# A change to a kernel

A Trainium2 kernel in raw Bass. Each change is traced through the code before it is run; then its result is given, and at the end why.

## The inputs

From the reference program:

~~~python
D_MODEL = 1024
BATCH = 1
SEQ = 256
DEPTH = 2
HEAD_DIM = 64
A_Q_HEADS = 8
A_KV_HEADS = 2
A_BLOCK = 128
WINDOW = 128
ROPE_THETA = 10000.0
B_HEADS = 8
GRID_W = 64
NA_MAX_KH = 8
NA_KW = 16
NA_QBLOCK_W = 16
NA_SPAN_W = 2 * NA_KW
A_Q_DIM = A_Q_HEADS * HEAD_DIM
A_KV_DIM = A_KV_HEADS * HEAD_DIM
B_DIM = B_HEADS * HEAD_DIM
ATTN_IN = A_Q_DIM + 2 * A_KV_DIM + 3 * B_DIM
ATTN_OUT = A_Q_DIM + B_DIM
SSM_D_INNER = 2 * D_MODEL
SSM_HEAD_DIM = 64
SSM_HEADS = SSM_D_INNER // SSM_HEAD_DIM
SSM_GROUPS = 8
SSM_STATE = 128
SSM_CONV = 5
SSM_CHUNK = 128
SSM_CONV_DIM = SSM_D_INNER + 2 * SSM_GROUPS * SSM_STATE
SSM_IN = SSM_D_INNER + SSM_CONV_DIM + 2 * SSM_HEADS
D_FF = 4 * D_MODEL
DN_ALPHA = (2 * DEPTH) ** 0.25
DN_BETA = (8 * DEPTH) ** -0.25
LN_EPS = 1e-5
RMS_EPS = 1e-5
NEG_INF = -1e30
N_ATTN_LAYERS = (DEPTH + 1) // 2
N_SSM_LAYERS = DEPTH // 2
EPS = 1e-6
BLOCK_Q = 128
RET_HEADS = 4
RET_DK = 64
RET_DV = 128
RET_CHUNK = 128
FOX_HEADS = 4
FOX_DH = 128
MLA_HEADS = 4
def setup_inputs(seed=0):
    out = dict(first_inputs(seed))
    for name, value in second_inputs(seed + 1).items():
        if name != "x":
            out[name + "_2"] = value
    return out
def setup_inputs(seed=0):
    import zlib
    import numpy as np
    out = dict(_drawn_inputs(seed))
    spreads = {}
    factors = {'attn_sink': 8.0,
     'attn_rpb': 5.934,
     'ssm_conv_b': 3.34,
     'ssm_D': 3.925,
     'mla_q_norm_g_2': 8.0,
     'mla_kv_norm_g_2': 5.379,
     'gate_b_2': 8.0,
     'router_grp_b_2': 5.941,
     'router_exp_b_2': 8.0}
    for name, (base, spread) in spreads.items():
        noise = np.random.default_rng([zlib.crc32(name.encode()), seed]).standard_normal(out[name].shape)
        drawn = base * np.exp(spread * noise) if base else spread * noise
        out[name] = __import__('jax').numpy.asarray(drawn.astype(out[name].dtype))
    for name, factor in factors.items():
        out[name] = (out[name] * factor).astype(out[name].dtype)
    return out
~~~

## The kernel

This version passes the check below. Parts that the changes do not touch are left out, as marked.

~~~python
from contextlib import ExitStack
import numpy as np
import concourse.bass as bass
from concourse import mybir
F32 = mybir.dt.float32
I32 = mybir.dt.int32
ALU = mybir.AluOpType
ACT = mybir.ActivationFunctionType
AX = mybir.AxisListType.X
P = 128
T = 256
D = 1024
NEG = -1e30
NRING = 4
SLAB = 4096
# ... lines 16 to 26 left out
    def at(self, *key):
        if self.counting:
            return []
        return self.known[key]
class Counted:
    def then_inc(self, sem, n=1):
        return self
# ... lines 34 to 39 left out
class Engine:
# ... lines 41 to 45 left out
    def wait_ge(self, *events):
        need = {}
        for ev in events:
            for sem, value in ev if isinstance(ev, list) else [ev] if ev else []:
                need[sem] = max(need.get(sem, 0), value)
        for sem, value in need.items():
            if self.past.get(sem, 0) < value:
                self.past[sem] = value
                self.e.wait_ge(self.sems[sem], value)
    def then_inc(self, ins, *keys):
        self.n[self.sem] = self.n.get(self.sem, 0) + 1
        ins.then_inc(self.sems[self.sem], 1)
        ev = (self.sem, self.n[self.sem])
        for key in keys:
            self.board.put(key if isinstance(key, tuple) else (key,), ev)
        return ev
# ... lines 62 to 65 left out
        for key in keys:
            self.board.put(key if isinstance(key, tuple) else (key,), ev)
        return ev
    def mm(self, o, lhsT, rhs, start, stop):
        return self.e.matmul(o, lhsT=lhsT, rhs=rhs, start=start, stop=stop, skip_group_check=True)
    def act(self, o, i, func, bias=0.0, scale=1.0, acc=None):
        if acc is None:
            return self.e.activation(o, i, func, bias=bias, scale=scale)
        return self.e.activation(o, i, func, bias=bias, scale=scale, accum_out=acc)
    def ts(self, o, i, s1, s2, op0, op1=None):
        if s2 is None:
            return self.e.tensor_scalar(o, i, s1, None, op0)
        return self.e.tensor_scalar(o, i, s1, s2, op0, op1)
    def stt(self, o, i0, s, i1, op0, op1):
        return self.e.scalar_tensor_tensor(out=o, in0=i0, scalar=s, in1=i1, op0=op0, op1=op1)
    def tt(self, o, a, b, op):
        return self.e.tensor_tensor(o, a, b, op)
    def cp(self, o, i):
        if self.name == "act":
            return self.e.copy(o, i)
        return self.e.tensor_copy(o, i)
    def red(self, o, i, op):
        return self.e.tensor_reduce(o, i, AX, op)
    def recip(self, o, i):
        return self.e.reciprocal(o, i)
class Places:
# ... lines 92 to 98 left out
    def take(self, key, hold=False):
# ... lines 100 to 107 left out
    def drop(self, key):
        self.turn.append(self.home[key])
# ... lines 110 to 113 left out
        self.ap, self.size, self.pos = ap, size, 0
    def get(self, *shape):
        n = 1
        for s in shape:
            n *= s
        a = self.ap[:, self.pos:self.pos + n]
        self.pos += n
        assert self.pos <= self.size, (self.pos, self.size)
        if len(shape) == 2:
            a = a.rearrange("p (a b) -> p a b", a=shape[0])
        if len(shape) == 3:
            a = a.rearrange("p (a b c) -> p a b c", a=shape[0], b=shape[1])
        return a
def build(nc, d, out, consts):
    with ExitStack() as ctx:
        board = Board()
        at = board.at
        def sb(name, shape, dt=F32):
            return ctx.enter_context(nc.sbuf_tensor(name, shape, dt))
        psb = [ctx.enter_context(nc.psum_tensor(f"ps{i}", [P, 512], F32))[:, :] for i in range(8)]
        banks = Places(psb)
        ringt = sb("ring", [P, NRING * SLAB])
        X = sb("X", [P, 2, D])[:, :, :]
        XTGB = sb("XTGB", [P, SLAB])[:, :]
        XT = XTGB[:, 0:2048].rearrange("p (c t) -> p c t", c=8)
        GB = XTGB[:, 2048:SLAB].rearrange("p (a f) -> p a f", a=2)
        small = sb("small", [P, 512])[:, :]
        C = {}
# ... lines 142 to 147 left out
        ASZ = 32072
        TOP = ASZ - 3 * SLAB
        arena = Arena(sb("arena", [P, ASZ])[:, :], ASZ)
        arena.pos = ASZ - sum(consts[name] for name in FIRST)
# ... lines 152 to 164 left out
        for e in ("pe", "act", "dve", "pool"):
            for st in STAGES:
                sems[f"{e}_{st}"] = ctx.enter_context(nc.semaphore(f"s_{e}_{st}"))
# ... lines 168 to 178 left out
        def load(sp, key, src, kc, n, hold=False):
# ... lines 180 to 184 left out
        def slab(sp, key, name, off, kc, n, hold=False):
            load(sp, key, d[name][off:off + P * kc * n].rearrange("(p f) -> p f", p=P), kc, n, hold)
        def slabs_in_halves(sp, keys, name, offs, kc, n, by_chunk, sem):
            place = {}
            for h in range(2):
                for j, (key, off) in enumerate(zip(keys, offs)):
# ... lines 191 to 200 left out
                    else:
                        hs = slice(h * n // 2, (h + 1) * n // 2)
# ... lines 203 to 220 left out
        def bank(pe, *key, hold=False):
            i, was = banks.take(key, hold)
            if was is not None:
                pe.wait_ge(at("read", *was))
            return psb[i]
        def ps_of(*key):
            return banks.of(key)
        def bcast(src):
            return src.partition_broadcast(P)
        def gemm_t1(pe, key, s, n, t, ready=None, kcs=8, xt=XT, mid=None):
# ... lines 231 to 240 left out
        def gemm_t(pe, key, s, n, by_t=None, kcs=8, xt=XT):
            for t in range(2):
                gemm_t1(pe, key, s, n, t, by_t[t] if by_t else None, kcs, xt)
        def gemm_f(pe, key, s, nf, kcs=8, xt=XT, also=None, mid=None):
# ... lines 245 to 266 left out
        def turned(e, key, t, dst, n, done):
# ... lines 268 to 273 left out
        def keep_clock(pe, key, n):
            for i in range(n):
                ps = bank(pe, "idle", key, i)
                pe.then_inc(pe.mm(ps, C["ident"], C["tri"], True, True), ("read", "idle", key, i))
# ... lines 278 to 282 left out
        def rows_turned_act(act, n, t, g, b, *events):
            act.wait_ge(at("xt", n, t, 0), *events)
            for c in range(4):
                ins = act.act(XT[:, c, t * P:(t + 1) * P], ps_of("xt", n, t, 0)[:, c * P:(c + 1) * P], ACT.Identity,
                              scale=g[:, c:c + 1], bias=b[:, c:c + 1])
# ... lines 288 to 337 left out
        def rstd(pool, o, before, *done):
# ... lines 339 to 402 left out
        arena.pos = 0
# ... lines 404 to 439 left out
        def attn_pe(pe):
# ... lines 441 to 520 left out
            def between(what):
                for j in what:
                    if j < 10:
                        proj(j)
                    else:
                        out_a(j - 10)
# ... lines 527 to 543 left out
        def attn_act(act):
# ... lines 545 to 579 left out
            def between(what):
                for j in what:
                    if j < 10:
                        proj(j)
# ... lines 584 to 673 left out
        def ada_dve(v, l, n, acc, ab, between=None):
# ... lines 675 to 696 left out
        def ada_b_pool(pool, l, ab):
            rows = d["ada_b"][12 * l:12 * l + 12, :].rearrange("(r j) n -> j r n", j=4)
# ... lines 699 to 942 left out
        arena.pos = 0
# ... lines 944 to 955 left out
        dmod = [nc.dram_tensor(f"mod{l}", (12, 512), F32).ap() for l in range(2)]
        def keep_mod(pool, l):
            pool.wait_ge(at("modc", l))
            rows = dmod[l].rearrange("(r j) n -> j r n", j=4)
# ... lines 960 to 1000 left out
        arena.pos = 0
# ... lines 1002 to 1014 left out
        arena.pos = s_pos
# ... lines 1016 to 1082 left out
        def ssm_pe(pe):
            pe.stage("ssm")
            def turn_x(g):
                for t in range(2):
                    ps = bank(pe, "sx", t, g)
                    pe.wait_ge(at("xc", 2 * g), at("xc", 2 * g + 1))
                    for j in range(4):
                        ins = pe.e.transpose(ps[:, j * P:(j + 1) * P], xcT[:, 4 * g + j, t * P:(t + 1) * P], C["ident"])
                    pe.then_inc(ins, ("sx", t, g))
# ... lines 1092 to 1248 left out
        def ssm_dve(v):
# ... lines 1250 to 1299 left out
            def least(i):
# ... lines 1301 to 1357 left out
        arena.pos = 0
        C["dmask"] = arena.get(consts["dmask"])
        f_at = arena.pos
        arena.pos = SLAB
# ... lines 1362 to 1366 left out
        GATE = {2: arena.ap[:, ASZ - D:ASZ], 5: arena.get(D)}
# ... lines 1368 to 1370 left out
        arena.pos = xbase + 12 * T
# ... lines 1372 to 1383 left out
        arena.pos = xbase
        hX[1] = [arena.get(4, P) for _ in range(4)]
        arena.pos = TOP + 2 * SLAB
        hS[1] = [arena.get(4, T) for _ in range(3)]
        assert arena.pos <= ASZ - D
        rs2 = small[:, 60:62]
# ... lines 1390 to 1392 left out
        def rms_var(v, n, t):
            v.wait_ge(at("sq", n, t))
            v.then_inc(v.ts(rs2[:, t:t + 1], rs2[:, t:t + 1], 1.0 / D, 1e-6, ALU.mult, ALU.add), ("var", n, t))
        def rms_rows(e, n, t, hh, x, c0=0, c1=8):
# ... lines 1397 to 1484 left out
        arena.pos = xbase
# ... lines 1486 to 1498 left out
        arena.pos = after_misc
# ... lines 1500 to 1516 left out
        arena.pos = after_misc
# ... lines 1518 to 1524 left out
        arena.pos = keep
        m_bufs = att_bufs()
        arena.pos = max(att_end, arena.pos)
# ... lines 1528 to 1540 left out
        arena.pos = work
        mg = arena.get(8, T)
        sq_out = arena.ap[:, arena.pos:arena.pos + D]
        m_t = [arena.get(2, T) for _ in range(2)]
        m_o = [arena.get(512) for _ in range(2)]
# ... lines 1546 to 1627 left out
        def slab_results(v, l, k, r):
            c11, c12, c21, c22 = block_parts(l, k)
            done = block_done(l, k)
# ... lines 1631 to 1726 left out
        def branch_results(v, l, br, between):
            c = branch_parts(XT if br else mg)
            c11, c12, c21, c22 = c
            gate = branch_parts(gT[:, br * 8:br * 8 + 8, :])
# ... lines 1731 to 1784 left out
        def causal_pe(pe, l, br, h, what, v_, bufs):
# ... lines 1786 to 1793 left out
            else:
                ps = bank(pe, "cv", *k, h)
                pe.wait_ge(at("cpt", *k, h), at("v", *k))
                hs = slice(h * P, h * P + P)
# ... lines 1798 to 1847 left out
        def mix_pe(pe, l, nn):
# ... lines 1849 to 1865 left out
            ob = [bank(pe, "ro", l, t, hold=True) for t in range(2)]
            for i in range(2):
# ... lines 1868 to 1876 left out
                for h in (2 * i, 2 * i + 1):
                    gap(h)
                    s_ = r_s[h % 2]
                    hs = slice(h * P, h * P + P)
# ... lines 1881 to 1929 left out
            for t in range(2):
# ... lines 1931 to 1934 left out
                pe.then_inc(ins, ("qp", l, t), *([("free", ("wq", l))] if t else []))
# ... lines 1936 to 1944 left out
            for t in range(2):
# ... lines 1946 to 1948 left out
                pe.then_inc(ins, ("vm", l, t), *([("free", ("wkv", l))] if t else []))
# ... lines 1950 to 1980 left out
            ws = [weights(("ow", l, n)) for n in range(2)]
            ps = bank(pe, "rc", l)
            pe.wait_ge(at("rwg", l))
            pe.then_inc(pe.mm(ps[:, 0:36], C["ones"], rsum, True, True), ("rc", l))
# ... lines 1985 to 2022 stand in the diff
                s, r = divmod(n, 4)
                if r == 0:
                    slab_first(act, l, OF_GATE[s])
                elif s:
                    for j in ((0, 1), (2,), (3,))[r - 1]:
                        gate_out(4 * s - 4 + j)
            def gate_out(q):
                act.wait_ge(at("gsum", l, q // 4), at("hgb", l))
                act.then_inc(act.act(gT[:, q, :], gT[:, q, :], ACT.Tanh, bias=gb[:, q:q + 1], scale=0.5), ("gate", l, q))
            act.wait_ge(at("misc", l, 0))
            act.then_inc(act.cp(misc[:, 0, :], ps_of("misc", l, 0)[:, 0:452]), ("misc ready", l), ("read", "misc", l, 0))
            slab_first(act, l, 0)
            slab_first(act, l, 1)
            for t in range(2):
                turned(act, ("rqT", l), t, rqT, 2, ("rT", l))
# ... lines 2038 to 2052 left out
            for t in range(2):
                act.wait_ge(k)
                k = act.then_inc(act.act(sq_q, misc[:, t, 4:260], ACT.Square, acc=rs_q[:, t:t + 1]), ("mq sq", l))
            k = None
            for t in range(2):
                act.wait_ge(k)
                k = act.then_inc(act.act(sq_k, misc[:, t, 260:388], ACT.Square, acc=rs_k[:, t:t + 1]), ("mkv sq", l))
# ... lines 2060 to 2072 left out
            for h in range(0, 4, 2):
                act.wait_ge(at("qn", l, h))
                act.then_inc(act.act(qnT[:, h:h + 2, :], two(ps_of("qn", l, h)), ACT.Copy, scale=MS), ("mla ready", l),
                             ("read", "qn", l, h))
            act.wait_ge(at("kn", l, 0))
            act.then_inc(act.cp(knT[:, 0:2, :], two(ps_of("kn", l, 0))), ("mla ready", l), ("read", "kn", l, 0))
            act.wait_ge(at("vm", l, 0))
            act.then_inc(act.cp(vM[:, 0, :], ps_of("vm", l, 0)), ("v", 2, l), ("read", "vm", l, 0))
# ... lines 2081 to 2094 left out
                gate_out(q)
            for br in BR_BLOCKS:
                branch_first(act, l, br)
            x_turned(act, l, 0, 0)
            act.wait_ge(at("rows", nn + 1, 0))
# ... lines 2100 to 2109 stand in the diff
                gain_dve(v, 1)
            def gates(q):
                slab_results(v, l, OF_GATE[q // 4], q % 4)
                for k, part in SUMS.get(q, ()):
                    slab_sums(v, l, k, part)
            v.wait_ge(at("gate_b", l), at("XT", nn, 1))
            v.then_inc(v.ts(gb, gb, 0.5, None, ALU.mult), ("hgb", l))
            k = None
            v.wait_ge(at("rope2"))
            for t in range(2):
                if t:
                    x_sums(v, l, nn)
                    for part in range(3):
                        slab_sums(v, l, 0, part)
# ... lines 2124 to 2128 left out
            v.then_inc(v.cp(misc[:, 1, :], ps_of("misc", l, 1)[:, 0:452]), ("misc ready", l), ("read", "misc", l, 1))
# ... lines 2130 to 2159 left out
            v.then_inc(v.ts(rs8, mv8[:, :, 1], 1.0, 1e-6, ALU.mult, ALU.add), ("rvar", l))
# ... lines 2161 to 2238 left out
            v.then_inc(v.cp(knT[:, 2:4, :], two(ps_of("kn", l, 2))), ("mla ready", l), ("read", "kn", l, 2))
            v.wait_ge(at("vm", l, 1))
            v.then_inc(v.cp(vM[:, 1, :], ps_of("vm", l, 1)), ("v", 2, l), ("read", "vm", l, 1))
# ... lines 2242 to 2274 left out
            k = v.then_inc(v.stt(g, g, 1.0, rgain[:, l, :], ALU.add, ALU.mult))
            v.wait_ge(k)
            v.then_inc(v.tt(rwg, rw, g.unsqueeze(2).to_broadcast([P, 8, 36]), ALU.mult), ("rwg", l))
            k = v.then_inc(v.tt(rws, rw, rcol[l][:, 0, :].unsqueeze(2).to_broadcast([P, 8, 36]), ALU.mult))
            v.wait_ge(k)
            v.then_inc(v.red(rsum, rws.rearrange("p c e -> p e c"), ALU.add), ("rwg", l))
            for fp in range(4):
                m_, t_ = mg[:, 2 * fp:2 * fp + 2, :], m_t[fp % 2]
                g_ = gT[:, 16 + 2 * fp:18 + 2 * fp, :]
                v.wait_ge(at("br", l, 2, fp), at("gate", l, 16 + 2 * fp), at("gate", l, 17 + 2 * fp))
                k = v.then_inc(v.stt(t_, g_, 1.0, two(ps_of("br", l, 2, fp)), ALU.add, ALU.mult), ("read", "br", l, 2, fp))
                v.wait_ge(k, at("mg 1", l, fp // 2 * 2), at("mg 1", l, fp // 2 * 2 + 1))
                v.then_inc(v.tt(m_, m_, t_, ALU.add), ("mg", l, fp), ("free", ("extra", l)))
            v.wait_ge(at("MOD", l, 2))
            v.wait_ge(at("rc", l), at("router_b"))
            v.then_inc(v.tt(rbias[:, l, :], rbias[:, l, :], ps_of("rc", l)[:, 0:36], ALU.add), ("rbias", l), ("read", "rc", l))
# ... lines 2291 to 2316 stand in the diff
            if l:
                gate_rows(pool, 1, 2, at("free", last_over_gate[0]))
                gate_rows(pool, 1, 5, at("xy ready", 0, NP - 1, 1))
                pool.wait_ge(at("free", last_over_mask[0]))
                pool.landed(pool.e.dma_start(C["dmask"], d["const_dmask"]), "dmask", ("dmask", 1))
# ... lines 2322 to 2326 left out
            rstd(pool, rs8, at("rvar", l), ("rrstd", l))
            pool.wait_ge(at("yT", l, 0))
            pool.landed(pool.e.dma_start(fbb, bcast(d["fox_fb"][l:l + 1, :])), "fox_fb", ("fox_fb", l))
            rstd(pool, rs_q, at("mq var", l), ("mq rstd", l))
            rstd(pool, rs_k, at("mkv var", l), ("mkv rstd", l))
            rms_pool(pool, nn + 1)
        arena.pos = xbase + 2 * SLAB
        cw = arena.get(2, 2, 32)
        code, wc = cw[:, :, 0, :], cw[:, :, 1, :]
        mgm = arena.get(2, 36)
        msk, gm = mgm[:, :, 0:32], mgm[:, :, 32:36]
        gcode = arena.get(2, 4)
        lg = arena.get(2, 36)
        m1, sel = arena.get(2, 8), arena.get(2, 8)
        pg, pgs = arena.get(2, P), arena.get(2, P)
        pgt = arena.get(T)
        cs = arena.get(2, 8)
        psel = arena.get(P)
        pw = arena.get(P)
        pwt2 = arena.get(2 * P)
        pwt = [pwt2[:, k * P:(k + 1) * P] for k in range(2)]
        xr = arena.get(D)
        xg = arena.get(8, P)
        xr_q = xr.rearrange("p (c q) -> p c q", c=8)
        x_s = x_h = arena.get(512)
        x_y = arena.get(D)
        x_ht_at = arena.pos
        x_ht = arena.get(4, P)
        assert arena.pos <= TOP
# ... lines 2356 to 2361 stand in the diff
        ptok = {NP - 2: pg.rearrange("p t s -> p (t s)"), NP - 1: pwt2}
        def general_views():
            w1, w3, w2 = slots[0:3]
            return (w1.rearrange("p (c n) -> p c n", c=8), w3.rearrange("p (c n) -> p c n", c=8),
                    w2.rearrange("p (c n) -> p c n", c=4))
# ... lines 2367 to 2381 left out
        def general_pe(pe, l):
            w1v, w3v, w2v = general_views()
            pe.wait_ge(at("gen rows", l))
# ... lines 2385 to 2505 left out
        def moe_pool(pool, l, nn):
            pool.stage(f"moe{l}")
            pool.wait_ge(at("rows", nn - 1, 0), at("rows", nn - 1, 1))
            pool.landed(pool.e.dma_start(dkeep[l], X), "keep", ("keep", l))
            if l == 0:
                pool.landed(pool.e.dma_start(gb, d["gate_b"][P:2 * P, :]), "gate_b", ("gate_b", 1))
            else:
                pool.wait_ge(at("free", last_over_gate[l]))
                pool.landed(pool.e.dma_start(GATE[2], bcast(d["final_g"][0:1, :])), "gb", ("gb", "final"))
            general(pool, l, flag_reg(pool, l), general_pool)
# ... lines 2516 to 2533 stand in the diff
                ps = bank(pe, name, l, g)
                pe.wait_ge(at("pg", l, g), at("code", l) if name == "gc" else at("wc", l))
                if name == "gcw":
                    pe.wait_ge(at("code", l))
                k = {"gc": slice(0, 1), "gw": slice(1, 2), "gcw": slice(0, 2)}[name]
                for t in range(2):
                    ins = pe.mm(ps[:, 0:16].rearrange("p (k e) -> p k e", k=2)[:, k, :], pg[:, t, :],
                                cw[:, t, k, 8 * g:8 * g + 8], t == 0, t == 1)
                pe.then_inc(ins, (name, l, g))
            def turn_g(g):
                ps = bank(pe, "pgt", l, g)
                for t in range(2):
                    ins = pe.e.transpose(ps[:, t * P:(t + 1) * P], pg[:, t, :], C["ident"])
                pe.then_inc(ins, ("pgt", l, g))
            def gather(i, c0):
                pe.wait_ge(at("psel", l, i), at("xr ready", l, i // 4, 0), at("xr ready", l, i // 4, 1))
# ... lines 2550 to 2552 left out
                pe.then_inc(ins, ("xg", l, i, c0))
            def turn_w(i):
                ps = bank(pe, "pw", l, i)
                pe.wait_ge(at("pw", l, i))
                if i not in ptok:
                    ins = pe.e.transpose(ps[:, 0:P], pw, C["ident"])
                else:
                    pe.wait_ge(at("pgt ready", l, NG - 1))
                    ins = pe.mm(ps[:, 0:T], pw, pgt, True, True)
                pe.then_inc(ins, ("pwt", l, i))
            def inner(i, nm):
# ... lines 2564 to 2566 left out
                for c in range(8):
                    pe.wait_ge(at("xg ready", l, i, c // 4 * 4 if i else c // 2 * 2))
                    if c == 4 and i == NP - 1 and nm == "exp_w3":
                        pe.wait_ge(at("w half", (nm, l, i, 0)), at("w half", (nm, l, i, 1)))
# ... lines 2571 to 2573 left out
                    if c == 3 and i == 0:
                        pe.then_inc(ins, ("free half", (nm, l, i, 0)), ("free half", (nm, l, i, 1)))
                pe.then_inc(ins, (nm, l, i), ("free", (nm, l, i, 0)), ("free", (nm, l, i, 1)))
# ... lines 2577 to 2582 left out
            def outer(i):
# ... lines 2584 to 2586 left out
                def part(f, n):
# ... lines 2588 to 2591 left out
                if i < NP - 1:
# ... lines 2593 to 2595 left out
                    pe.then_inc(ins, ("xy", l, i, 0), ("xy", l, i, 1), ("free", ("exp_w2", l, i, 0)),
                                ("free", ("exp_w2", l, i, 1)))
                else:
                    for n in range(2):
                        if n:
                            pe.wait_ge(at("w half", ("exp_w2", l, i, 0)), at("w half", ("exp_w2", l, i, 1)))
# ... lines 2602 to 2605 left out
                        pe.then_inc(ins, ("xy", l, i, n), *([("free", ("exp_w2", l, i, j)) for j in range(2)] if n else []))
# ... lines 2607 to 2614 left out
            def scatter(g):
                for n in range(2):
                    pe.wait_ge(at("pgt ready", l, g), at("yg", l, g, n))
                    for t in range(2):
                        ps = bank(pe, "xo", l, g, t, n)
                        pe.then_inc(pe.mm(ps, pgt[:, t * P:(t + 1) * P], x_y[:, n * 512:(n + 1) * 512], True, True),
                                    ("xo", l, g, t, n))
            def to_tokens(i, n, ts_):
                g = NG + i - (NP - 2)
                pe.wait_ge(at("pwt ready", l, i), at("xy ready", l, i, n))
                for t in ts_:
# ... lines 2626 to 2637 stand in the diff
            for i in range(NP):
                inner(i, "exp_w1")
                if i == 0:
                    group_cols(0, "gw")
                    for t in range(2):
                        ins = pe.mm(rank[:, 64:100], C["ones"], mgm[:, t, :], t == 0, t == 1)
                    pe.then_inc(ins, ("counts", l))
                    banks.drop(("rank", l))
# ... lines 2646 to 2649 left out
                elif i % 4 == 3 and i + 1 < NP:
                    for n in range(2):
                        group_rows(i // 4 + 1, n)
# ... lines 2653 to 2689 left out
        def moe_act(act, l, nn):
            act.stage(f"moe{l}")
            def turned_x(i):
                for c0 in (0, 4) if i else (0, 2, 4, 6):
                    act.wait_ge(at("xg", l, i, c0))
# ... lines 2695 to 2699 left out
                    act.then_inc(ins, ("xg ready", l, i, c0), ("read", "xg", l, i, c0))
            def group_rows(g):
                for n in range(2):
                    act.wait_ge(at("xr", l, g, n))
                    if g:
                        act.wait_ge(at("xg", l, 4 * g - 1, 4))
                    act.then_inc(act.cp(xr_q[:, :, n * 64:(n + 1) * 64],
                                        ps_of("xr", l, g, n).rearrange("p (q c) -> p c q", c=8)), ("xr ready", l, g, n),
                                 ("read", "xr", l, g, n))
# ... lines 2709 to 2712 left out
            for i in range(NP):
# ... lines 2714 to 2723 left out
                act.then_inc(act.cp(x_ht, ps_of("xht", l, i).rearrange("p (a b) -> p a b", a=4)),
# ... lines 2725 to 2730 left out
            if l == 0:
                square_act(act, nn, 0, hrows, X, *av_done(l, 0))
                rms_rows(act, nn, 0, hrows, X, 4, 8)
                square_act(act, nn, 1, hrows, X, *av_done(l, 1))
                for t in range(2):
                    rms_turned_act(act, 1, nn, t)
        def moe_dve(v, l, nn):
# ... lines 2738 to 2775 stand in the diff
                v.wait_ge(at(name, l, g))
                k = {"gc": slice(0, 1), "gw": slice(1, 2), "gcw": slice(0, 2)}[name]
                v.then_inc(v.cp(cs[:, k, :], ps_of(name, l, g)[:, 0:16].rearrange("p (k e) -> p k e", k=2)[:, k, :]),
                           *([("gc in", l, g)] if name != "gw" else []), *([("gw in", l, g)] if name != "gc" else []),
                           ("read", name, l, g))
            def group_turned(g):
                v.wait_ge(at("pgt", l, g))
# ... lines 2783 to 2801 stand in the diff
                if i >= 1:
                    v.wait_ge(at("xg", l, i - 1, 4 if i > 1 else 6), at("pw", l, i - 1))
                v.then_inc(v.tt(psel.rearrange("p (e s) -> p e s", e=2),
                                C["iota"][:, 0:CAP].unsqueeze(1).to_broadcast([P, 2, CAP]),
                                cs[:, 0, j:j + 2].unsqueeze(2).to_broadcast([P, 2, CAP]), ALU.is_equal), ("psel", l, i))
            def weigh(i):
                j = 2 * (i % 4)
                v.wait_ge(at("psel", l, i), at("gw in", l, i // 4))
                if i >= 1:
                    v.wait_ge(at("pwt", l, i - 1))
                v.then_inc(v.tt(pw.rearrange("p (e s) -> p e s", e=2), psel.rearrange("p (e s) -> p e s", e=2),
                                cs[:, 1, j:j + 2].unsqueeze(2).to_broadcast([P, 2, CAP]), ALU.mult), ("pw", l, i))
            def weights_turned(i):
                v.wait_ge(at("pwt", l, i))
                if i in ptok:
                    if i == NP - 1:
                        v.wait_ge(at("xc", l, i - 2, 1))
                    v.then_inc(v.cp(ptok[i], ps_of("pw", l, i)[:, 0:T]), ("pwt ready", l, i), ("read", "pw", l, i))
                    return
                if i >= 2:
                    v.wait_ge(at("xc", l, i - 2, 1))
# ... lines 2823 to 2829 stand in the diff
            v.then_inc(v.tt(ex[:, :, 4:12], sel, bc2(s4[:, :, 1:2], 8), ALU.subtract), ("ex", l))
            v.wait_ge(at("exp ex", l))
            v.then_inc(v.red(s4[:, :, 3:4], ex[:, :, 0:4], ALU.add))
            k = v.then_inc(v.red(s4[:, :, 4:5], ex[:, :, 4:12], ALU.add))
            v.wait_ge(k)
# ... lines 2835 to 2838 left out
            k = v.then_inc(v.tt(pr_, pr_, m1, ALU.mult))
            v.wait_ge(k)
            k = v.then_inc(v.red(s4[:, :, 7:8], pr_, ALU.add))
# ... lines 2842 to 2848 left out
            v.then_inc(v.tt(four(wc), per_group(gm), per_expert(pr_), ALU.mult), ("wc", l))
            def group_sum(g, n):
                v.wait_ge(at("xc", l, LAST[g], n), at("MOD", l, 5))
                v.then_inc(v.tt(x_y[:, n * 512:(n + 1) * 512], ys[n], GATE[5][:, n * 512:(n + 1) * 512], ALU.mult),
# ... lines 2853 to 2860 left out
            def rows_out(i, n):
                hs = slice(n * 512, (n + 1) * 512)
# ... lines 2863 to 2878 left out
            v.then_inc(v.red(small[:, 170:171], ps[:, 64:96], ALU.max), ("read", "rank", l))
            k = v.then_inc(v.red(small[:, 172:173], ps[:, 96:100], ALU.max), ("read", "rank", l))
            v.wait_ge(k)
            k = v.then_inc(v.stt(small[:, 170:171], small[:, 172:173], CAP / P, small[:, 170:171], ALU.mult, ALU.max))
# ... lines 2883 to 2936 left out
        def end_dve(v):
            v.stage("end")
            for t in range(2):
                rms_var(v, 9, t)
                v.wait_ge(at("rstd", 9, t), at("gb", "final"))
                for n in range(2):
                    hs = slice(n * 512, (n + 1) * 512)
                    v.then_inc(v.stt(X[:, t, hs], X[:, t, hs], rs2[:, t:t + 1], GATE[2][:, hs], ALU.mult, ALU.mult),
                               ("out", t, n))
        def end_sp(sp):
            for t in range(2):
                for n in range(2):
                    hs = slice(n * 512, (n + 1) * 512)
# ... lines 2950 to 3033 left out
def constants():
# ... lines 3035 to 3056 left out
    for h in range(4):
        lg = np.log1p(-np.exp2(-5.0 - h))
# ... lines 3059 to 3061 left out
        m1 = np.where(q1 >= i, np.exp(lg * np.maximum(q1 - i, 0)), 0.0)
# ... lines 3063 to 3157 left out
~~~

## The check

Each version is built for the chip and then run in the instruction-level simulator with its race detector on. The run must end, and the outputs must be finite and agree with the reference within bounds. A version can fail by a data race, a semaphore race, a deadlock, NaN or inf, wrong values, a read of memory that it has not written, or a refusal by the build. The simulator fills memory that was never written with NaN and refuses most reads of bytes that still belong to an earlier tile.

## Change 1, to the kernel above

~~~diff
--- before.py
+++ after.py
@@ -1985,38 +1985,69 @@
             def turn_x(t, n):
                 turn(pe, ("xr", l, n), t, lambda c: X[:, t, n * 512 + c * P:n * 512 + (c + 1) * P], 4,
                      at("rows half", nn + 1, t, n))
-            def router(t, n):
-                ps = ps_of("rt", l, t) if n else bank(pe, "rt", l, t, hold=True)
-                pe.wait_ge(at("xrT", l, t, n))
-                for c in range(4 * n, 4 * n + 4):
+            def router(t, c0, c1):
+                ps = ps_of("rt", l, t) if c0 else bank(pe, "rt", l, t, hold=True)
+                for c in range(c0, c1):
+                    pe.wait_ge(at("xrT", l, t, c))
                     ins = pe.mm(ps[:, 0:36], XT[:, c, t * P:(t + 1) * P], rwg[:, c, :], c == 0, c == 7)
-                if n:
+                if c1 == 8:
                     pe.then_inc(ins, ("rt", l, t), *([("free", ("router", l))] if t else []))
                     banks.drop(("rt", l, t))
-            def out(t, n, **between):
-                ps = bank(pe, "ob", l, t, n)
+            def turn_pair(c0):
+                ps = bank(pe, "xr pair", l, c0)
+                pe.wait_ge(at("rows part", nn + 1, c0))
+                for c in range(c0, c0 + 2):
+                    ins = pe.e.transpose(ps[:, (c - c0) * P:(c - c0 + 1) * P], X[:, 1, c * P:(c + 1) * P], C["ident"])
+                pe.then_inc(ins, ("xr pair", l, c0))
+            def out(t, n, h=None, **between):
+                ps = bank(pe, "ob", l, t, n) if h is None else bank(pe, "ob quarter", l, h)
+                a, b = (0, 512) if h is None else (256 * h, 256 * h + 256)
                 pe.wait_ge(at("w", ("ow", l, n)))
                 for c in range(8):
                     if f"before_{c}" in between:
                         between[f"before_{c}"]()
                     pe.wait_ge(at("mg", l, c // 2))
-                    ins = pe.mm(ps, mg[:, c, t * P:(t + 1) * P], ws[n][:, c, :], c == 0, c == 7)
-                pe.then_inc(ins, ("ob", l, t, n), *([("free", ("ow", l, n))] if t else []))
+                    ins = pe.mm(ps[:, 0:b - a], mg[:, c, t * P:(t + 1) * P], ws[n][:, c, a:b], c == 0, c == 7)
+                if h is None:
+                    pe.then_inc(ins, ("ob", l, t, n), *([("free", ("ow", l, n))] if t else []))
+                else:
+                    pe.then_inc(ins, ("ob quarter", l, h), ("free", ("ow", l, n)))
+            def group_rank():
+                ps = bank(pe, "grank", l, hold=True)
+                pe.wait_ge(at("gm", l, 0))
+                pe.then_inc(pe.mm(ps[:, 0:4], C["lt"], gm[:, 0, :], True, True), ("grank", l, 0))
+                pe.mm(ps[:, 4:8], C["ones"], gm[:, 0, :], True, False)
+            def expert_rank():
+                ps = bank(pe, "rank", l, hold=True)
+                pe.wait_ge(at("msk", l, 0))
+                pe.then_inc(pe.mm(ps[:, 0:32], C["lt"], msk[:, 0, :], True, True), ("rank", l, 0))
+                pe.mm(ps[:, 32:64], C["ones"], msk[:, 0, :], True, False)
+            def first_rows(n):
+                ps = bank(pe, "xr", l, 0, n, hold=True)
+                pe.wait_ge(at("pgs", l, 0, 0))
+                pe.mm(ps, pgs[:, 0, :], X[:, 0, n * 512:(n + 1) * 512], True, False)
             out(0, 0)
             out(0, 1, before_4=lambda: turn_x(0, 0))
-            out(1, 0, before_3=lambda: turn_x(0, 1), before_6=lambda: router(0, 0))
-            out(1, 1, before_2=lambda: router(0, 1), before_4=lambda: turn_x(1, 0))
-            router(1, 0)
-            keep_clock(pe, ("rows", l), 1)
-            turn_x(1, 1)
-            keep_clock(pe, ("turned", l), 1)
-            router(1, 1)
+            out(1, 0, before_3=lambda: turn_x(0, 1), before_6=lambda: router(0, 0, 4))
+            out(1, 1, 0, before_2=lambda: router(0, 4, 8), before_6=lambda: turn_x(1, 0))
+            out(1, 1, 1, before_4=group_rank, before_7=lambda: router(1, 0, 4))
+            turn_pair(4)
+            expert_rank()
+            first_rows(0)
+            router(1, 4, 6)
+            turn_pair(6)
+            first_rows(1)
+            router(1, 6, 8)
             keep_clock(pe, ("logits", l), 1)
         def x_turned(e, l, t, n):
             e.wait_ge(at("xr", l, n, t, 0))
             ins = e.cp(XT[:, 4 * n:4 * n + 4, t * P:(t + 1) * P],
                        ps_of("xr", l, n, t, 0).rearrange("p (a b) -> p a b", a=4))
-            e.then_inc(ins, ("xrT", l, t, n), ("read", "xr", l, n, t, 0))
+            e.then_inc(ins, *[("xrT", l, t, c) for c in range(4 * n, 4 * n + 4)], ("read", "xr", l, n, t, 0))
+        def pair_turned(e, l, c0):
+            e.wait_ge(at("xr pair", l, c0))
+            ins = e.cp(XT[:, c0:c0 + 2, P:T], ps_of("xr pair", l, c0)[:, 0:256].rearrange("p (a b) -> p a b", a=2))
+            e.then_inc(ins, ("xrT", l, 1, c0), ("xrT", l, 1, c0 + 1), ("read", "xr pair", l, c0))
         def mix_act(act, l, nn):
             act.stage(f"mix{l}")
             def gap(n):
@@ -2100,10 +2131,12 @@
             k = act.then_inc(act.act(sq_out, X[:, 0, :], ACT.Square, acc=rs2[:, 0:1]), ("sq", nn + 1, 0))
             x_turned(act, l, 0, 1)
             x_turned(act, l, 1, 0)
-            for n in range(2):
-                act.wait_ge(at("rows half", nn + 1, 1, n), k)
-                act.then_inc(act.act(sq_out[:, n * 512:(n + 1) * 512], X[:, 1, n * 512:(n + 1) * 512], ACT.Square, scale=1.0 / 32,
-                                     acc=small[:, 171:172] if n else rs2[:, 1:2]), ("sq", nn + 1, 1))
+            for c0, c1, total in ((0, 4, rs2[:, 1:2]), (4, 6, small[:, 171:172]), (6, 8, small[:, 174:175])):
+                if c0 == 4:
+                    pair_turned(act, l, 4)
+                act.wait_ge(at("rows part", nn + 1, c0), k)
+                act.then_inc(act.act(sq_out[:, c0 * P:c1 * P], X[:, 1, c0 * P:c1 * P], ACT.Square, scale=1.0 / 32, acc=total),
+                             ("sq part", nn + 1, c0))
         def mix_dve(v, l, nn):
             v.stage(f"mix{l}")
             if l == 0:
@@ -2291,26 +2324,35 @@
             def logits(t):
                 v.wait_ge(at("rt", l, t), at("rbias", l), at("rstd", nn + 1, t))
                 v.then_inc(v.stt(lg[:, t, :], ps_of("rt", l, t)[:, 0:36], rs2[:, t:t + 1], rbias[:, l, :], ALU.mult,
-                                 ALU.add), ("lg", l), ("read", "rt", l, t))
-            for t in range(2):
-                for n in range(2):
-                    o = m_o[n]
-                    hs = slice(n * 512, (n + 1) * 512)
-                    v.wait_ge(at("ob", l, t, n))
-                    k = v.then_inc(v.stt(o, ps_of("ob", l, t, n), 0.5, GATE[2][:, n * 512:(n + 1) * 512], ALU.mult,
-                                         ALU.mult),
-                                   ("read", "ob", l, t, n), *([("free", ("gate row", l))] if t and n else []))
-                    v.wait_ge(k)
-                    v.then_inc(v.tt(X[:, t, hs], X[:, t, hs], o, ALU.add), ("rows", nn + 1, t),
-                               ("rows half", nn + 1, t, n))
-                if t:
-                    x_turned(v, l, 1, 1)
-                    logits(0)
-                if t == 0:
-                    rms_var(v, nn + 1, 0)
-                else:
-                    v.wait_ge(at("sq", nn + 1, 1))
-                    v.then_inc(v.ts(rs2[:, 1:2], rs2[:, 1:2], small[:, 171:172], 1e-6, ALU.add, ALU.add), ("var", nn + 1, 1))
+                                 ALU.add), ("lg", l, t), ("read", "rt", l, t))
+            def add_out(t, c0, c1, key):
+                hs = slice(c0 * P, c1 * P)
+                o = m_o[c0 // 4][:, c0 % 4 * P:c0 % 4 * P + (c1 - c0) * P]
+                v.wait_ge(at(*key))
+                k = v.then_inc(v.stt(o, ps_of(*key)[:, 0:(c1 - c0) * P], 0.5, GATE[2][:, hs], ALU.mult, ALU.mult),
+                               ("read", *key), *([("free", ("gate row", l))] if t and c1 == 8 else []))
+                v.wait_ge(k)
+                v.then_inc(v.tt(X[:, t, hs], X[:, t, hs], o, ALU.add), ("rows", nn + 1, t),
+                           ("rows part", nn + 1, c0) if t else ("rows half", nn + 1, t, c0 // 4),
+                           *([("rows half", nn + 1, t, 0)] if t and c0 == 0 else []))
+            for n in range(2):
+                add_out(0, 4 * n, 4 * n + 4, ("ob", l, 0, n))
+            rms_var(v, nn + 1, 0)
+            add_out(1, 0, 4, ("ob", l, 1, 0))
+            logits(0)
+            best_group(v, l, 0)
+            beaten_experts(v, l, 0)
+            add_out(1, 4, 6, ("ob quarter", l, 0))
+            first_places(v, l, nn + 1, 0)
+            best_experts(v, l, 0)
+            first_selector(v, l, 0)
+            add_out(1, 6, 8, ("ob quarter", l, 1))
+            expert_places(v, l, 0)
+            v.wait_ge(at("sq part", nn + 1, 0), at("sq part", nn + 1, 4))
+            k = v.then_inc(v.ts(rs2[:, 1:2], rs2[:, 1:2], small[:, 171:172], 1e-6, ALU.add, ALU.add))
+            pair_turned(v, l, 6)
+            v.wait_ge(k, at("sq part", nn + 1, 6))
+            v.then_inc(v.ts(rs2[:, 1:2], rs2[:, 1:2], small[:, 174:175], None, ALU.add), ("var", nn + 1, 1))
             logits(1)
         def mix_pool(pool, l, nn):
             pool.stage(f"mix{l}")
@@ -2356,6 +2398,48 @@
         arena.pos = x_ht_at
         ex, tm = arena.get(2, 12), arena.get(2, 32)
         pr_, s4 = arena.get(2, 8), arena.get(2, 16)
+        beat4, beat8 = arena.get(16), arena.get(256)
+        worse = arena.get(32)
+        assert arena.pos <= TOP
+        def best_group(v, l, t):
+            x, w = lg[:, t, 0:4], beat4.rearrange("p (a b) -> p a b", a=4)
+            least = C["beats"].rearrange("p (a b) -> p a b", a=8)[:, 0:4, 0:4]
+            v.wait_ge(at("lg", l, t))
+            k = v.then_inc(v.tt(w, x.unsqueeze(1).to_broadcast([P, 4, 4]), x.unsqueeze(2).to_broadcast([P, 4, 4]), ALU.subtract))
+            v.wait_ge(k)
+            k = v.then_inc(v.tt(w, w, least, ALU.is_gt))
+            v.wait_ge(k)
+            k = v.then_inc(v.red(gm[:, t, :], w, ALU.add))
+            v.wait_ge(k)
+            v.then_inc(v.ts(gm[:, t, :], gm[:, t, :], 0.5, None, ALU.is_lt), ("gm", l, t), ("gm", l))
+        def beaten_experts(v, l, t):
+            x = lg[:, t, 4:36].rearrange("p (g e) -> p g e", g=4)
+            w = beat8.rearrange("p (g a b) -> p g a b", g=4, a=8)
+            least = C["beats"].rearrange("p (a b) -> p a b", a=8)
+            k = v.then_inc(v.tt(w, x.unsqueeze(2).to_broadcast([P, 4, 8, 8]), x.unsqueeze(3).to_broadcast([P, 4, 8, 8]),
+                                ALU.subtract))
+            v.wait_ge(k)
+            v.then_inc(v.tt(w, w, least.unsqueeze(1).to_broadcast([P, 4, 8, 8]), ALU.is_gt), ("beat8", l, t))
+        def first_places(v, l, n, t):
+            v.wait_ge(at("grank", l, t), at("gm", l, t), at("rstd", n, t))
+            k = v.then_inc(v.stt(gcode[:, t, :], ps_of("grank", l)[:, 4 * t:4 * t + 4], 1.0, gm[:, t, :], ALU.add, ALU.mult),
+                           ("gcode", l), ("read", "grank", l))
+            v.wait_ge(k)
+            v.then_inc(v.ts(pgs[:, t, :], C["iota"], gcode[:, t, 0:1], rs2[:, t:t + 1], ALU.is_equal, ALU.mult),
+                       ("pgs", l, 0, t))
+        def best_experts(v, l, t):
+            four = lambda x: x.rearrange("p (g e) -> p g e", g=4)
+            v.wait_ge(at("beat8", l, t))
+            k = v.then_inc(v.red(four(worse), beat8.rearrange("p (g a b) -> p g a b", g=4, a=8), ALU.add))
+            v.wait_ge(k)
+            v.then_inc(v.stt(four(msk[:, t, :]), four(worse), 1.5, gm[:, t, :].unsqueeze(2).to_broadcast([P, 4, 8]), ALU.is_lt,
+                             ALU.mult), ("msk", l, t), ("msk", l))
+        def first_selector(v, l, t):
+            v.then_inc(v.ts(pg[:, t, :], C["iota"], gcode[:, t, 0:1], None, ALU.is_equal), ("pg", l, 0))
+        def expert_places(v, l, t):
+            v.wait_ge(at("rank", l, t), at("msk", l, t))
+            v.then_inc(v.stt(code[:, t, :], ps_of("rank", l)[:, 32 * t:32 * t + 32], 1.0, msk[:, t, :], ALU.add, ALU.mult),
+                       ("code", l))
         LAST = (3, 7, 11, 13)
         HALVED = [[(nm, l, 0, j) for nm in ("exp_w1", "exp_w3") for j in range(2)] for l in range(2)]
         last_over_gate, last_over_mask = {}, {}
@@ -2516,18 +2600,21 @@
             rms_pool(pool, nn)
         def moe_pe(pe, l, nn):
             pe.stage(f"moe{l}")
-            ps = bank(pe, "grank", l)
-            pe.wait_ge(at("gm", l))
-            pe.mm(ps[:, 0:8].rearrange("p (t g) -> p t g", t=2), C["lt"], gm, True, False)
-            pe.then_inc(pe.mm(ps[:, 4:8], C["ones"], gm[:, 0, :], False, True), ("grank", l))
-            def group_rows(g, n, between=None):
+            ps = ps_of("grank", l)
+            pe.wait_ge(at("gm", l, 1))
+            pe.then_inc(pe.mm(ps[:, 4:8], C["lt"], gm[:, 1, :], False, True), ("grank", l, 1))
+            banks.drop(("grank", l))
+            def last_rows(n):
+                pe.wait_ge(at("pgs", l, 0, 1))
+                pe.then_inc(pe.mm(ps_of("xr", l, 0, n), pgs[:, 1, :], X[:, 1, n * 512:(n + 1) * 512], False, True),
+                            ("xr", l, 0, n))
+                banks.drop(("xr", l, 0, n))
+            def group_rows(g, n):
                 pe.wait_ge(at("pgs", l, g), at("rows", nn - 1, 0), at("rows", nn - 1, 1))
                 if g >= 2:
                     pe.wait_ge(*[at("sum", l, g - 2, t, n) for t in range(2)])
                 ps = bank(pe, "xr", l, g, n)
                 for t in range(2):
-                    if t and between:
-                        between()
                     ins = pe.mm(ps, pgs[:, t, :], X[:, t, n * 512:(n + 1) * 512], t == 0, t == 1)
                 pe.then_inc(ins, ("xr", l, g, n))
             def group_cols(g, name):
@@ -2626,12 +2713,12 @@
                     ps = bank(pe, "xo", l, g, t, n)
                     pe.then_inc(pe.mm(ps, ptok[i][:, t * P:(t + 1) * P], x_y[:, n * 512:(n + 1) * 512], True, True),
                                 ("xo", l, g, t, n))
-            group_rows(0, 0)
-            rank = bank(pe, "rank", l, hold=True)
-            pe.wait_ge(at("msk", l))
-            pe.mm(rank[:, 0:64].rearrange("p (t e) -> p t e", t=2), C["lt"], msk, True, False)
-            pe.then_inc(pe.mm(rank[:, 32:64], C["ones"], msk[:, 0, :], False, True), ("rank", l))
-            group_rows(0, 1, lambda: group_cols(0, "gc"))
+            last_rows(0)
+            rank = ps_of("rank", l)
+            pe.wait_ge(at("msk", l, 1))
+            pe.then_inc(pe.mm(rank[:, 32:64], C["lt"], msk[:, 1, :], False, True), ("rank", l, 1))
+            last_rows(1)
+            group_cols(0, "gc")
             for c0 in (0, 2, 4, 6):
                 gather(0, c0)
             ys = [bank(pe, "ys", l, n, hold=True) for n in range(2)]
@@ -2738,38 +2825,20 @@
             v.stage(f"moe{l}")
             def bc2(x, n):
                 return x.to_broadcast([P, 2, n])
-            def best(x, n, many, mask, k, *done):
-                w = pw[:, 0:2 * n * n].rearrange("p (t a b) -> p t a b", t=2, a=n)
-                v.wait_ge(k)
-                k = v.then_inc(v.tt(w, x.unsqueeze(2).to_broadcast([P, 2, n, n]), x.unsqueeze(3).to_broadcast([P, 2, n, n]),
-                                    ALU.subtract))
-                v.wait_ge(k)
-                least = C["beats"].rearrange("p (a b) -> p a b", a=8)[:, 0:n, 0:n]
-                k = v.then_inc(v.tt(w, w, least.unsqueeze(1).to_broadcast([P, 2, n, n]), ALU.is_gt))
-                v.wait_ge(k)
-                k = v.then_inc(v.red(mask, w, ALU.add))
-                v.wait_ge(k)
-                return v.then_inc(v.ts(mask, mask, many - 0.5, None, ALU.is_lt), *done)
             def four(x):
                 return x.rearrange("p t (g e) -> p t g e", g=4)
             def per_group(x):
                 return x.unsqueeze(3).to_broadcast([P, 2, 4, 8])
             def per_expert(x):
                 return x.unsqueeze(2).to_broadcast([P, 2, 4, 8])
-            def groups():
-                v.wait_ge(at("grank", l), at("gm", l))
-                v.then_inc(v.stt(gcode, ps_of("grank", l)[:, 0:8].rearrange("p (t g) -> p t g", t=2), 1.0, gm, ALU.add,
-                                 ALU.mult), ("gcode", l), ("read", "grank", l))
             def group_places(g):
                 v.wait_ge(at("gcode", l), at("rstd", nn - 1, 0), at("rstd", nn - 1, 1))
-                if g:
-                    v.wait_ge(at("xr", l, g - 1, 1))
+                v.wait_ge(at("xr", l, g - 1, 1))
                 for t in range(2):
                     v.then_inc(v.ts(pgs[:, t, :], C["iota"], gcode[:, t, g:g + 1], rs2[:, t:t + 1], ALU.is_equal, ALU.mult),
                                ("pgs", l, g))
-                if g:
-                    v.wait_ge(at("pgt", l, g - 1),
-                              *([at("gcw", l, g - 1)] if g > 1 else [at("gc", l, 0), at("gw", l, 0)]))
+                v.wait_ge(at("pgt", l, g - 1),
+                          *([at("gcw", l, g - 1)] if g > 1 else [at("gc", l, 0), at("gw", l, 0)]))
                 v.then_inc(v.tt(pg, C["iota"].unsqueeze(1).to_broadcast([P, 2, P]),
                                 gcode[:, :, g:g + 1].to_broadcast([P, 2, P]), ALU.is_equal), ("pg", l, g))
             def group_cols(g, name):
@@ -2783,19 +2852,13 @@
                 if g:
                     v.wait_ge(at("xo", l, g - 1, 1, 1))
                 v.then_inc(v.cp(pgt, ps_of("pgt", l, g)[:, 0:T]), ("pgt ready", l, g), ("read", "pgt", l, g))
-            k = best(lg[:, :, 0:4], 4, 1, gm, at("lg", l), ("gm", l))
-            v.wait_ge(k)
-            k = v.then_inc(v.tt(four(tm), four(lg[:, :, 4:36]), per_group(gm), ALU.mult))
-            v.wait_ge(k)
-            k = v.then_inc(v.red(sel, tm.rearrange("p t (g e) -> p t e g", g=4), ALU.add))
-            groups()
-            group_places(0)
-            k = best(sel, 8, 2, m1, k)
-            v.wait_ge(k)
-            v.then_inc(v.tt(four(msk), per_group(gm), per_expert(m1), ALU.mult), ("msk", l))
+            best_group(v, l, 1)
+            beaten_experts(v, l, 1)
+            first_places(v, l, nn - 1, 1)
+            best_experts(v, l, 1)
+            first_selector(v, l, 1)
+            expert_places(v, l, 1)
             ps = ps_of("rank", l)
-            v.wait_ge(at("rank", l))
-            v.then_inc(v.stt(code, ps[:, 0:64].rearrange("p (t e) -> p t e", t=2), 1.0, msk, ALU.add, ALU.mult), ("code", l))
             def places(i):
                 j = 2 * (i % 4)
                 v.wait_ge(at("gc in", l, i // 4))
@@ -2823,7 +2886,12 @@
                 v.then_inc(v.cp(pwt[i % 2], ps_of("pw", l, i)[:, 0:P]), ("pwt ready", l, i), ("read", "pw", l, i))
             group_cols(0, "gc")
             places(0)
+            k = v.then_inc(v.tt(four(tm), four(lg[:, :, 4:36]), per_group(gm), ALU.mult))
+            v.then_inc(v.red(m1, msk.rearrange("p t (g e) -> p t e g", g=4), ALU.add))
+            v.wait_ge(k)
+            k = v.then_inc(v.red(sel, tm.rearrange("p t (g e) -> p t e g", g=4), ALU.add))
             v.then_inc(v.red(s4[:, :, 0:1], lg[:, :, 0:4], ALU.max))
+            v.wait_ge(k)
             k = v.then_inc(v.red(s4[:, :, 1:2], sel, ALU.max))
             v.wait_ge(k)
             v.then_inc(v.tt(ex[:, :, 0:4], lg[:, :, 0:4], bc2(s4[:, :, 0:1], 4), ALU.subtract), ("ex", l))
~~~

### Trace

1. Hunks in order.
- H1 (mix_pe): `router` takes chunk ranges and waits on `xrT` per chunk. New `turn_pair` (bank "xr pair"), `out` with 256-column quarters (bank "ob quarter"), and `group_rank`, `expert_rank`, `first_rows`, which hold banks "grank", "rank", "xr l 0 n". New `pair_turned` writes `XT[:, c0:c0+2, P:T]`.
- H2 (mix_act): Square of row tile 1 in three parts, accumulators `rs2[:,1:2]`, `small[:,171]`, `small[:,174]`.
- H3 (mix_dve): `add_out`, tile-0 routing moved into the mix stage, the variance in two adds.
- H4: arena `beat4`, `beat8`, `worse`; six DVE helpers writing `gm`, `gcode`, `pgs`, `pg`, `msk`, `code`.
- H5, H6 (moe_pe): the t=1 matmuls finish the held banks; `last_rows`.
- H7, H8, H9 (moe_dve): `best` and `groups` removed, tile-1 helpers called, `m1` and `sel` recomputed.

2. Bank "grank", written-bits. `group_rank` issues `mm(ps[:, 0:4], lt, gm0, True, True)`, then `mm(ps[:, 4:8], ones, gm0, True, False)`. The Trainium skill, "PSUM — Partial Sum Buffer", states that a first matmul clears the bits of the whole bank, not the data. The second clears the bits of columns 0:4, keeps their data, and sets the bits of 4:8. In moe_pe `mm(ps[:, 4:8], lt, gm1, False, True)` adds onto 4:8. Columns 4:8 hold ones·gm0 + lt·gm1, the same sum as before. "rank" repeats this with 0:32 and 32:64. The later counts matmul at 64:100 starts with `True` and leaves 0:64 data alone. The values are sound.

3. Bank "grank", ordering. The event is attached to the first matmul: `pe.then_inc(pe.mm(ps[:, 0:4], ...), ("grank", l, 0))`. The second matmul into `ps[:, 4:8]` carries no event. The reader in `first_places(v, l, nn+1, 0)` waits `at("grank", l, t), at("gm", l, t), at("rstd", n, t)` and reads `ps_of("grank", l)[:, 0:4]`. Does any earlier DVE wait cover the second matmul?
- PE order: `out(1,1,0)` ends with ("ob quarter", l, 0). Then `out(1,1,1)` runs c=0..3, `group_rank` at `before_4`, then c=4..7, and ("ob quarter", l, 1).
- DVE order before `first_places`: `add_out(1,4,6)` waits ("ob quarter", l, 0), which is a PE count lower than ("grank", l, 0).
- The highest PE count the DVE has seen is therefore that of the first matmul.
- `rstd` for t=0 comes from the pool after `rms_var(v, nn+1, 0)`, earlier still.

The DVE read of columns 0:4 is unordered against the PE write of columns 4:8. Both lie in the same bank, on all 128 partitions. The same skill page states that two engines on one bank and quadrant collide even at disjoint columns, and that guarding goes by bank, not by address. The second matmul issues directly behind the one that releases the reader. This is a bank conflict with no closing line.

4. Bank "rank". `expert_rank` has the same shape: the event ("rank", l, 0) sits on the write to 0:32, and the write to 32:64 has none. `expert_places(v, l, 0)` waits `at("rank", l, t)` only. The preceding `add_out(1,6,8)` waits ("ob quarter", l, 1), which PE signals before `turn_pair(4)` and `expert_rank`. The read of 0:32 is again unordered against the write of 32:64, a second conflict later in the program.

5. The t=1 matmuls. `mm(ps[:, 4:8], lt, gm1)` waits ("gm", l, 1), a DVE count above that of the t=0 read in `first_places`. That orders it after the read. The wait on ("msk", l, 1) covers "rank" in the same way. The t=1 readers wait on events attached to the last matmul into each bank before the read.

6. Bank count. Live during `out(1,1,1)` are, among others, "ob quarter" 1, "grank" (held) and "rt" 1 (held from `router(1,0,4)`). After that come "xr pair" 4, "rank", "xr 0 0", "xr pair" 6 and "xr 0 1". At most five banks are held (grank, rank, rt 1, xr 0 0, xr 0 1), leaving three of eight to rotate. `take` is left out, so the rotation itself cannot be run.

7. Cycle of waits.
- `group_rank` needs ("gm", l, 0). That needs `logits(0)`, which needs ("rt", l, 0) from `router(0,4,8)` inside quarter 0, issued earlier.
- `router(1,0,4)` needs ACT `x_turned(act, l, 1, 0)`, fed by `turn_x(1,0)` in quarter 0, which waits "rows half" (1, 0) from `add_out(1,0,4)`.
- `turn_pair(4)` needs "rows part" 4, and `expert_rank` needs ("msk", l, 0). Both come before `add_out(1,6,8)` on the DVE.
- `expert_places` waits on `expert_rank`, which does not wait on anything later.
- `turn_pair(6)` needs "rows part" 6, and `router(1,6,8)` needs `pair_turned(v, l, 6)`, whose DVE predecessors wait only "sq part" 0 and 4.
- ACT `pair_turned(act, l, 4)` follows part 0 and needs only `turn_pair(4)`.

The chain has no loop.

8. Variance and rows. Three accumulators are summed: part 0 + part 4 + 1e-6, then + part 6 under `v.wait_ge(k, at("sq part", nn + 1, 6))`. Scale 1/32 squared gives 1/1024 = 1/D. Quarter h covers weight columns 256h to 256h+256 of `ws[1]`, that is columns 512+256h onward. `add_out(1,4,6)` maps to 512:768 and `add_out(1,6,8)` to 768:1024, with `m_o[1]` offsets 0 and 256. `small[:,174]` must be otherwise free; any other use would be in the lines left out.

9. Same-engine neighbours.
- `beaten_experts` reads `lg[:, t]` after `best_group` waited ("lg", l, t).
- `first_selector` reads `gcode` after `v.wait_ge(k)` in `first_places`.
- `best_experts` reads `gm` after `first_places` waited on it.
- `beat8` is rewritten for t=1 after the wait on `k` that followed its t=0 reduce.
- In H9, `m1` is reduced from `msk`, whose t=1 write `expert_places` waited on.
- `tm` aliases `x_ht_at`, as before.
- `first_rows` reads `X[:, 0]`, which is covered by ("pgs", l, 0, 0), a later DVE count than both tile-0 `add_out` calls.
- `last_rows` no longer waits on "rows", but ("pgs", l, 0, 1) follows ("lg", l, 1) on the DVE, and that follows every row write through `var`.

10. Arena aliasing. `mgm`, `gcode`, `pg`, `pgs`, `cw`, `beat8` and `worse` start at `xbase + 2*SLAB` and are now written during the mix stage, all but `cw` while PE still reads `mg` and `ws[1]`. The values of `xbase`, `work` and the weight slots are left out, so an overlap cannot be tested. `lg` lies in the same block and was already written in mix. Any overlap with what PE still reads at the time of the write would also be a data race.

11. Selection. The mask is `worse < 1.5` per group, times `gm`, which keeps two experts in the chosen group. `gm < 0.5` keeps one group. Summing `msk` over g gives the old `m1`.

12. Weighing. Values, shapes and waits close. What stays open is step 3: the DVE read of "grank" columns 0:4 against the unsignalled matmul into columns 4:8 of the same bank, then step 4 on "rank". The missing order holds on every schedule. Whether it is reported depends on the detector treating disjoint columns of one bank as a conflict, which the Trainium skill does not say. The forecast is a PSUM bank conflict in layer 0's mix stage.

Verdict before the run: it fails with a data race (chance of passing: 36 in 100).

### Result

The version failed with a data race.

~~~text
PsumBankConflict: PSUM bank conflict (core 0): DVE READ(ps3) and the earlier PE WRITE(ps3) both use PSUM bank 3, partitions 0-31, and nothing orders them: the earlier instruction is PE instruction #2824 and engine DVE is only synchronized with PE instructions through #2823.
Prior Instruction I-4269 :  PE Matmult out=[dt.float32@ps3_set+4:[[512, 128], [1, 4]]] in=[dt.float32@arena_set+14136:[[32072, 128], [1, 4]], dt.float32@c_tri_set+128:[[512, 128], [1, 128]]] start_tensor_calc=True stop_tensor_calc=False tile_size=(128, 128) tile_position=(0, 0) 
Current Instruction I-18507 : DVE TensorScalarPtr wait:S[s_pe_mix0]>=130 out=[dt.float32@arena_set+14176:[[32072, 128], [1, 4]]] in=[dt.float32@ps3_set:[[512, 128], [1, 4]], 1, dt.float32@arena_set+14136:[[32072, 128], [1, 4]]] op0=AluOpType.add reverse0=False op1=AluOpType.mult reverse1=False apply_transpose=False is_tensor_scalar_addr=False is_scalar_tensor_tensor=True is_tensor_tensor_scan=False negate_second_output=False  update:S[s_dve_mix0]++1
~~~

## Trying a fix

Step 3 found it. PE #2824, I-4269, is the unsignalled write at `ps3_set+4`; DVE I-18507, reading `ps3_set`, waits `s_pe_mix0>=130`, covering #2823. The release must move to each bank's last tile-0 matmul; `expert_rank`, step 4, needs the same.

~~~diff
--- before.py
+++ after.py
@@ -2016,11 +2016,11 @@
                 ps = bank(pe, "grank", l, hold=True)
                 pe.wait_ge(at("gm", l, 0))
-                pe.then_inc(pe.mm(ps[:, 0:4], C["lt"], gm[:, 0, :], True, True), ("grank", l, 0))
-                pe.mm(ps[:, 4:8], C["ones"], gm[:, 0, :], True, False)
+                pe.mm(ps[:, 0:4], C["lt"], gm[:, 0, :], True, True)
+                pe.then_inc(pe.mm(ps[:, 4:8], C["ones"], gm[:, 0, :], True, False), ("grank", l, 0))
             def expert_rank():
                 ps = bank(pe, "rank", l, hold=True)
                 pe.wait_ge(at("msk", l, 0))
-                pe.then_inc(pe.mm(ps[:, 0:32], C["lt"], msk[:, 0, :], True, True), ("rank", l, 0))
-                pe.mm(ps[:, 32:64], C["ones"], msk[:, 0, :], True, False)
+                pe.mm(ps[:, 0:32], C["lt"], msk[:, 0, :], True, True)
+                pe.then_inc(pe.mm(ps[:, 32:64], C["ones"], msk[:, 0, :], True, False), ("rank", l, 0))
             def first_rows(n):
                 ps = bank(pe, "xr", l, 0, n, hold=True)
~~~

Matmuls complete in program order, so an event on the second one covers both writes before the DVE reads either bank. The semaphore totals, matmul order, written-bits and values stay the same, and neither second matmul needs anything from the waiting reader, so no cycle arises. The next writes wait for `gm` and `msk` of tile 1. A hidden fault remains possible in the early arena writes of step 10, whose addresses are left out; a pass is likelier. Chance of passing: 77 in 100.

The patched version passed the check.

The run confirms that with each event on the bank's second matmul the check reports no conflict, and that the early arena writes the forecast left open brought none; the patched version was not run on a chip. The patch cures the fault. It gives up only the reader's start before that second matmul, and keeps the early routing. The `expert_rank` hunk was not tested alone. No other printed place needs it.

## Why change 1 failed

The rule that decides the case comes from the Trainium skill, "PSUM — Partial Sum Buffer": two engines on one bank and quadrant collide even at disjoint columns, so guarding goes by bank. Before the change the ("grank", l) and ("rank", l) events sat on the last matmul into the bank that came before the read.

On a chip (not run), an overlap of the two accesses would raise a collision error and could corrupt the read.

The trace in hindsight. Step 3 decided it and named the pair that the message reports. The "rank" fault of step 4 was not reported, since the run stopped earlier; the patched version does not have it. Step 4 is false in "only": `expert_places` also waits `at("msk", l, t)`, but that is the DVE's own event and orders no PE write. Step 7 is false in "wait only": ahead of `pair_turned(v, l, 6)` the DVE also waits for ("rank", l, 0) and for both "ob quarter" events, all signalled by PE before `turn_pair(6)`, so there is still no loop. Step 5 is false in "a DVE count above": semaphores are per stage, so ("gm", l, 1) and ("msk", l, 1) count on the DVE's `moe` semaphore and the t=0 reads on its `mix` one. The order still holds, because `best_group` for t=1 first waits ("lg", l, 1), a `mix` count above both reads. Step 9 is loose in "`tm` aliases `x_ht_at`": `ex` starts there, and `tm` starts 24 elements later, still inside `x_ht`. Step 10 is wrong about the start: only `cw` starts at `xbase + 2 * SLAB`, and `beat8` and `worse` lie inside `x_ht`. The result settles step 12's doubt: the detector counts disjoint columns of one bank as a conflict. Steps 6, 8 and 10 rested on left-out lines (`take`, any other uses of `small[:,174]`, `xbase`). The patched version differs from the failing one only in the two moved events, and its pass settles those three for the simulator only.

To carry over. When another engine reads part of a PSUM bank into which several matmuls write, check every matmul into the bank and quadrants that the reader touches, whatever columns it writes. Each must be ordered with the read, for example by an event that the reader waits on, placed on that matmul or a later one, or by a wait ahead of that matmul until the read is done.
